# A change to a kernel

A Trainium2 kernel in Tile for eight cores. Each change is traced through the code before it is run; then its result is given, and at the end why.

## The inputs

From the reference program:

~~~python
D_MODEL = 1024
BATCH = 1
SEQ = 2048
DEPTH = 1
CHUNK = 64
ATTN_HEADS = 16
ATTN_KV_HEADS = 2
HEAD_DIM = 64
WINDOW = 128
WINDOW_CHUNKS = WINDOW // CHUNK
ROPE_THETA = 500000.0
ROT_DIM = HEAD_DIM // 4
SSD_EXPAND = 2
SSD_INNER = SSD_EXPAND * D_MODEL
SSD_HEAD_DIM = 64
SSD_HEADS = SSD_INNER // SSD_HEAD_DIM
SSD_GROUPS = 4
SSD_STATE = 128
CONV_WIDTH = 4
N_BRANCHES = 2
ATTN_Q = ATTN_HEADS * HEAD_DIM
ATTN_KV = ATTN_KV_HEADS * HEAD_DIM
SSD_BC = SSD_GROUPS * SSD_STATE
CONV_DIM = SSD_INNER + 2 * SSD_BC
IN_WIDTHS = (ATTN_Q, ATTN_KV, ATTN_KV, ATTN_Q, SSD_INNER, CONV_DIM, SSD_HEADS, N_BRANCHES * D_MODEL)
IN_DIM = sum(IN_WIDTHS)
DEEPNORM_ALPHA = (2.0 * DEPTH) ** 0.25
DEEPNORM_BETA = (8.0 * DEPTH) ** -0.25
LN_EPS = 1e-5
RMS_EPS = 1e-5
DT_MIN = 1e-3
DT_MAX = 1e-1
kernel_name = 'hybrid_swa_sink_ssd_gated_merge_layer'
_drawn_inputs = setup_float32
def setup_float32(seed: int = 0) -> dict:
    key = jax.random.key(0)
    ks = jax.random.split(key, 20)
    f32 = jnp.float32
    nrm = lambda k, shape, s: jax.random.normal(k, shape, f32) * s
    u = jax.random.uniform(ks[10], (DEPTH, SSD_HEADS), f32)
    dt0 = jnp.exp(u * (math.log(DT_MAX) - math.log(DT_MIN)) + math.log(DT_MIN))
    dt_bias = dt0 + jnp.log(-jnp.expm1(-dt0))
    a_log = jnp.log(jax.random.uniform(ks[11], (DEPTH, SSD_HEADS), f32, 1.0, 16.0))
    return {
        'x': nrm(ks[0], (BATCH, SEQ, D_MODEL), 1.0),
        'c': nrm(ks[1], (BATCH, D_MODEL), 1.0),
        'w_ada': nrm(ks[2], (DEPTH, D_MODEL, 3 * D_MODEL), D_MODEL ** -0.5),
        'b_ada': nrm(ks[3], (DEPTH, 3 * D_MODEL), 0.02),
        'w_in': nrm(ks[4], (DEPTH, D_MODEL, IN_DIM), D_MODEL ** -0.5),
        'b_qkv': nrm(ks[5], (DEPTH, ATTN_Q + 2 * ATTN_KV), 0.02),
        'b_merge': nrm(ks[6], (DEPTH, N_BRANCHES * D_MODEL), 0.02),
        'attn_sinks': nrm(ks[7], (DEPTH, ATTN_HEADS), 1.0),
        'conv_w': nrm(ks[8], (DEPTH, CONV_WIDTH, CONV_DIM), CONV_WIDTH ** -0.5),
        'conv_b': nrm(ks[9], (DEPTH, CONV_DIM), 0.02),
        'dt_bias': dt_bias,
        'a_log': a_log,
        'd_skip': 1.0 + nrm(ks[12], (DEPTH, SSD_HEADS), 0.1),
        'ssd_norm_w': 1.0 + nrm(ks[13], (DEPTH, SSD_INNER), 0.1),
        'w_branch_attn': nrm(ks[14], (DEPTH, ATTN_Q, D_MODEL), ATTN_Q ** -0.5 * DEEPNORM_BETA),
        'w_branch_ssd': nrm(ks[15], (DEPTH, SSD_INNER, D_MODEL), SSD_INNER ** -0.5 * DEEPNORM_BETA),
        'w_out': nrm(ks[16], (DEPTH, D_MODEL, D_MODEL), D_MODEL ** -0.5 * DEEPNORM_BETA),
        'ln_g': 1.0 + nrm(ks[17], (DEPTH, D_MODEL), 0.1),
        'ln_b': nrm(ks[18], (DEPTH, D_MODEL), 0.02),
    }
def setup_float32(seed=0):
    import zlib
    import numpy as np
    out = dict(_drawn_inputs(seed))
    spreads = {}
    factors = {'b_ada': 8.0,
     'b_qkv': 37.167,
     'b_merge': 8.0,
     'attn_sinks': 34.538,
     'conv_b': 8.0,
     'd_skip': 8.0,
     'ssd_norm_w': 5.277,
     'ln_b': 2.925}
    for name, (base, spread) in spreads.items():
        noise = np.random.default_rng([zlib.crc32(name.encode()), seed]).standard_normal(out[name].shape)
        drawn = base * np.exp(spread * noise) if base else spread * noise
        out[name] = __import__('jax').numpy.asarray(drawn.astype(out[name].dtype))
    for name, factor in factors.items():
        out[name] = (out[name] * factor).astype(out[name].dtype)
    return out
def setup_inputs():
    return {k: jnp.asarray(v).astype(jnp.bfloat16) for k, v in setup_float32(0).items()}
~~~

## The kernel

This version passes the check below. Parts that the changes do not touch are left out, as marked.

~~~python
import math
import numpy as np
import concourse.bass as bass
from concourse.replica_groups import get_cc_xor_peer_info
from concourse import mybir
BF = mybir.dt.bfloat16
F32 = mybir.dt.float32
ACTF = mybir.ActivationFunctionType
ALU = mybir.AluOpType
AX = mybir.AxisListType
D = 1024
C_Q, C_K, C_V, C_GA, C_Z, C_X, C_DT, C_MG = 0, 1024, 1152, 1280, 2304, 4352, 7424, 7456
ALPHA = 2.0 ** 0.25
LN_EPS = 1e-5
RMS_EPS = 1e-5
ALL = [list(range(8))]
def input_shard_spec():
    ax = ("core_a", "core_b", "hbm")
    return {"w_ada": (None, None, ax), "b_ada": (None, ax)}
def _consts():
    import ml_dtypes
    i = np.arange(128)
    ident = (i[:, None] == i[None, :]).astype(np.float32)
    triu = (i[:, None] <= i[None, :]).astype(np.float32)
    low = (i[:, None] > i[None, :]).astype(np.float32)
# ... lines 26 to 36 left out
def kernel(tc, ins, outs):
    nc = tc.nc
    out = outs[0]
    V, S, G, T = nc.vector, nc.scalar, nc.gpsimd, nc.tensor
# ... lines 41 to 47 left out
    with ExitStack() as es:
        cp = es.enter_context(tc.tile_pool(name="const", bufs=1))
        wp = es.enter_context(tc.tile_pool(name="wstream", bufs=4))
        rp = es.enter_context(tc.tile_pool(name="rot", bufs=2))
        pg = es.enter_context(tc.tile_pool(name="psg", bufs=4, space=bass.MemoryType.PSUM))
        pw = es.enter_context(tc.tile_pool(name="psw", bufs=2, space=bass.MemoryType.PSUM))
        def pst(shape, dt=F32, name="g"):
            return pg.tile(shape, dt, name=name, tag="g")
        def psw(shape, dt=F32, name="w"):
            return pw.tile(shape, dt, name=name, tag="w")
        A = nc.scalar.dma_start
        Y = nc.sync.dma_start
        c_sb = cp.tile([128, 8], BF, name="c_sb")
        bada = cp.tile([1, 384], BF, name="bada")
        wada = cp.tile([128, 8, 384], BF, name="wada", tag="s_wada")
        cm = cp.tile([128, 384], BF, name="cm")
        xr = cp.tile([128, 3, D], BF, name="xr")
        rows1 = cp.tile([120, 128], BF, name="rows1")
        rows2 = cp.tile([32, 128], BF, name="rows2")
        bqkv = cp.tile([128, 1280], BF, name="bqkv")
        hp = cp.tile([128, 2, 32], BF, name="hp")
        flg = cp.tile([128, 2], F32, name="flg")
        cs = cp.tile([128, 4, 2, 16], F32, name="cs")
        wdt = cp.tile([128, 8, 32], BF, name="wdt")
# ... lines 72 to 76 left out
        tw = cp.tile([128, 1], F32, name="tw")
# ... lines 78 to 80 left out
        tc.add_manual_dep(
# ... lines 82 to 85 left out
        nhalf = cp.tile([128, 8], F32, name="nhalf")
        G.memset(nhalf[:], -0.5)
        G.dma_start(out=rows1[0:96, :], in_=ins["conv_w"][0].rearrange("k (f c) -> (k f) c", c=128))
        G.dma_start(out=rows1[96:120, :], in_=ins["conv_b"][0].rearrange("(f c) -> f c", c=128))
        warm = cp.tile([128, 1], F32, name="warm")
# ... lines 91 to 95 left out
        G.dma_start(out=flg[:], in_=flags_d[bass.ds(pid * 128, 128), :])
        Y(out=rows2[0:16, :], in_=ins["b_merge"][0].rearrange("(f c) -> f c", c=128))
        Y(out=rows2[16:32, :], in_=ins["ssd_norm_w"][0].rearrange("(f c) -> f c", c=128))
        ident, triu, low = cm[:, 0:128], cm[:, 128:256], cm[:, 256:384]
        def wtile(src, n=512, after=None, parts=1):
            w = wp.tile([128, 8, 512], BF, name="wchunk", tag="w")
            for i in range(parts):
                cl = slice(i * n // parts, (i + 1) * n // parts)
                d = nc.sync.dma_start(out=w[:, :, cl], in_=src[:, cl].rearrange("(k p) n -> p k n", p=128))
                if after is None:
                    continue
                tc.add_manual_dep(
                    d.ins, after.ins.name,
                    mybir.DependencyInfo(mybir.DependencyClass.Sync, mybir.DependencyReason.DATA),
                    reason="weights queue behind the ada exchange")
            return w
        def wload(c0, n=512, after=None, parts=1):
            return wtile(w_in[0, :, c0:c0 + n], n, after, parts)
        ones = cp.tile([128, 128], BF, name="ones")
        V.memset(ones[:], 1.0)
        hot = cp.tile([128, 512], BF, name="hot")
        V.memset(hot[:], 0.0)
        ps_hot = pst([128, 512], name="ps_hot")
        def warm_pe(n, src):
            for _ in range(n):
                T.matmul(ps_hot[:], ones[:], src, start=True, stop=True)
        warm_pe(8, hot[:])
        two = cp.tile([1, 1], BF, name="two")
        V.memset(two[:], 2.0)
        def after(a, b, why):
            tc.add_manual_dep(
                a.ins, b.ins.name,
                mybir.DependencyInfo(mybir.DependencyClass.NoSync, mybir.DependencyReason.DATA), reason=why)
        tc_ = cp.tile([128, 8], F32, name="tc_")
        sc = cp.tile([128, 8], BF, name="sc")
        ps_ada = [pst([128, 1], name="ps_ada") for _ in range(3)]
        mine = cp.tile([128, 3], F32, name="mine")
        with tc.high_priority():
            S.activation(tc_[:], c_sb[:], ACTF.Tanh, scale=0.5)
            sc_i = V.scalar_tensor_tensor(sc[:], tc_[:], 1.0, c_sb[:], op0=ALU.add, op1=ALU.mult)
            for h in range(2):
                for i in range(3):
                    isl = slice(i * 128, (i + 1) * 128)
                    for k in range(4 * h, 4 * h + 4):
                        T.matmul(ps_ada[i][:], wada[:, k, isl], sc[:, k:k + 1], start=(k == 0), stop=False)
                    if h == 1:
                        ada_i = T.matmul(ps_ada[i][:], bada[:, isl], two[:], start=False, stop=True)
            for i in range(3):
                mine_i = V.tensor_scalar(mine[:, i:i + 1], ps_ada[i][:], 0.5, None, op0=ALU.mult)
        after(T.matmul(ps_hot[:], ones[:], wada[:, 0:2, 0:256], start=True, stop=True), ada_i, "the ada exchange first")
        warm_pe(6, wada[:, 0:2, 0:256])
        every = cp.tile([128, 8, 3], F32, name="every")
# ... lines 148 to 152 left out
        xn = cp.tile([128, 3, D], BF, name="xn", tag="s_xn")
        st = cp.tile([128, 3, 2, 6], F32, name="st")
        mv = cp.tile([128, 3, 2], F32, name="mv")
        rs = cp.tile([128, 3], F32, name="rs")
        rows = [slice(64, 128), slice(0, 128), slice(0, 128)]
        def root(t):
            r = rows[t]
            g = G.tensor_tensor(rs[r, t:t + 1], rs[r, t:t + 1], nhalf[r, 0:1], op=ALU.pow)
            after(g, sent_i, "the ada exchange first")
            return g
        eps = cp.tile([128, 1], F32, name="eps")
        V.memset(eps[:], LN_EPS)
        sx = cp.tile([128, 3], F32, name="sx")
        jk = rp.tile([128, D], BF, name="jk", tag="th", bufs=2)
        S.activation(jk[:], xr[:, 1, :], ACTF.Copy, accum_out=sx[:, 0:1])
        S.activation(mv[:, 1, 0:1], sx[:, 0:1], ACTF.Copy, scale=1.0 / D)
        S.activation(sx[:, 1:2], sx[:, 0:1], ACTF.Copy, scale=-1.0 / (D * 32))
        jk = rp.tile([128, D], BF, name="jk", tag="th", bufs=2)
        S.activation(jk[:], xr[:, 1, :], ACTF.Square, scale=1.0 / 32, bias=sx[:, 1:2], accum_out=sx[:, 2:3])
        S.activation(rs[:, 1:2], sx[:, 2:3], ACTF.Identity, bias=eps[:, 0:1])
        warm_pe(5, jk[:, 0:512])
        def stats(t, prev):
            r = rows[t]
            for hh in range(2):
                b = V.bn_stats(st[r, t, hh, :], xr[r, t, hh * 512:(hh + 1) * 512])
                after(b, prev, "the ada exchange and the earlier tile first")
                b0 = b if hh == 0 else b0
            V.bn_aggr(mv[r, t, :], st[r, t, :, :].rearrange("p a b -> p (a b)"))
            return V.tensor_scalar(rs[r, t:t + 1], mv[r, t, 1:2], LN_EPS, None, op0=ALU.add), b0
        eps2_i, gate_i = stats(2, mine_i)
        p2_i = root(2)
# ... lines 184 to 188 left out
        for t in (2, 1, 0):
            r = rows[t]
            xn_i = V.tensor_scalar(xn[r, t, :], xr[r, t, :], mv[r, t, 0:1], rs[r, t:t + 1], op0=ALU.subtract, op1=ALU.mult)
        psr = pst([128, 120], BF, name="psr")
        T.transpose(psr[:], rows1[:], ident[0:120, 0:120])
        wcf = cp.tile([128, 120], F32, name="wcf")
        S.activation(wcf[:], psr[:], ACTF.Copy, scale=0.5)
        psr2 = pst([128, 32], BF, name="psr2")
        T.transpose(psr2[:], rows2[:], ident[0:32, 0:32])
        bmg = cp.tile([128, 16], F32, name="bmg")
        S.activation(bmg[:], psr2[:, 0:16], ACTF.Copy, scale=0.5)
        nwf = cp.tile([128, 16], F32, name="nwf")
        S.copy(nwf[:], psr2[:, 16:32])
        nw = cp.tile([128, 16], BF, name="nw")
        S.copy(nw[:], psr2[:, 16:32])
        hT = cp.tile([128, 8, 384], BF, name="hT")
        xps = [
            psw([128, 2, 512], BF, name="xps") if kk < 2 else pst([128, 2, 512], BF, name="xps") for kk in range(4)]
        for t in (2, 1, 0):
            r = rows[t]
            for k in range(8):
                T.transpose(xps[k // 2][:, k % 2, t * 128 + r.start:(t + 1) * 128], xn[r, t, k * 128:(k + 1) * 128], ident[r, r])
        ss = cp.tile([128, 16], F32, name="ss")
        adf = every[:].rearrange("p r i -> p (r i)")
        V.tensor_scalar(ss[:, 8:16], adf[:, 8:16], 1.0, None, op0=ALU.add)
        korder = (0, 4, 1, 2, 5, 3, 6, 7)
        for k in korder:
# ... lines 216 to 218 left out
            else:
                S.activation(hT[:, k, 64:384], src, ACTF.Identity, bias=adf[:, k:k + 1], scale=ss[:, 8 + k:9 + k])
            mask_i = V.tensor_scalar(hT[:, k, 125:128], hT[:, k, 125:128], flg[:, 0:1], None, op0=ALU.mult)
        hp2 = cp.tile([128, 2, 32], BF, name="hp2")
        d = G.dma_start(out=hp2[:, 0, :], in_=ins["d_skip"][0:1, :].broadcast_to([128, 32]))
        after(d, mask_i, "the norm first")
        d = G.dma_start(out=hp2[:, 1, 0:16], in_=ins["attn_sinks"][0:1, :].broadcast_to([128, 16]))
        after(d, mask_i, "the norm first")
        for i in range(2):
            d = G.dma_start(out=cs[:, 2 * i:2 * i + 2], in_=rope_d[bass.ds(pid * 256 + 64 + i * 64, 256), :].rearrange("(t p) (a b) -> p t a b", p=128, a=2))
            after(d, mask_i, "the norm first")
        def xbc_proj(w, j, f=None, eng=None, dst=None):
            p = pst([128, 259], name="ps_u")
            for i, k in enumerate(korder):
                T.matmul(p[:], w[:, k, j * 128:(j + 1) * 128], hT[:, k, 125:384], start=(i == 0), stop=(i == 7))
            u = rp.tile([128, 260], BF, name="u", tag="u", bufs=8)
            S.copy(u[:, 0:259], p[:])
            if f is None:
                return u
            acc = rp.tile([128, 256], F32, name="acc", tag="acc", bufs=4)
            S.activation(acc[:], p[:, 0:256], ACTF.Identity, scale=wcf[:, f:f + 1], bias=wcf[:, 96 + f:97 + f])
            for k in range(1, 4):
                (eng or V).scalar_tensor_tensor(acc[:], u[:, k:k + 256], wcf[:, k * 24 + f:k * 24 + f + 1], acc[:], op0=ALU.mult, op1=ALU.add)
            th = rp.tile([128, 512], F32, name="th", tag="th", bufs=2)
            S.activation(th[:, 0:256], acc[:], ACTF.Tanh)
            if dst is not None:
                V.scalar_tensor_tensor(dst, th[:, 0:256], 1.0, acc[:], op0=ALU.add, op1=ALU.mult)
                return None
            xT = rp.tile([128, 256], BF, name="xT", tag="xT", bufs=8)
            V.scalar_tensor_tensor(xT[:], th[:, 0:256], 1.0, acc[:], op0=ALU.add, op1=ALU.mult)
            return xT
        BT = cp.tile([128, 4, 256], BF, name="BT")
        CT = cp.tile([128, 4, 256], BF, name="CT")
        dtr = cp.tile([128, 2, 32], F32, name="dtr")
        ea = cp.tile([128, 32], F32, name="ea")
        dab = cp.tile([128, 2, 32], F32, name="dab")
        dt = cp.tile([128, 2, 32], F32, name="dt")
        adt = cp.tile([128, 2, 32], BF, name="adt")
        E = cp.tile([128, 8, 32], F32, name="E")
        W = cp.tile([128, 3, 32], F32, name="W")
        def dt_stage1():
            for t in range(2):
                for i, k in enumerate(korder):
                    T.matmul(ps_dt[:, t, 0:32], hT[:, k, 128 + t * 128:256 + t * 128], wdt[:, k, :], start=(i == 0), stop=(i == 7))
            V.tensor_tensor(dtr[:], ps_dt[:, :, 0:32], hp[:, 0:1, :].broadcast_to([128, 2, 32]), op=ALU.add)
            S.activation(ea[:], hp[:, 1, :], ACTF.Exp)
            S.activation(dab[:], dtr[:], ACTF.Abs)
            S.activation(dab[:], dab[:], ACTF.Exp, scale=-1.0)
            S.activation(dab[:], dab[:], ACTF.Ln, bias=1.0)
            V.scalar_tensor_tensor(dt[:], dtr[:], 0.0, dab[:], op0=ALU.max, op1=ALU.add)
            V.scalar_tensor_tensor(adt[:], dt[:], -1.0, ea[:].unsqueeze(1).broadcast_to([128, 2, 32]), op0=ALU.mult, op1=ALU.mult)
        def dt_stage2():
            ps_c = pst([128, 8, 32], name="ps_c")
            prog = [
                [(triu, 0)], [(triu, 1)], [(low, 0)], [(low, 1)],
                [(triu, 1), (ones[:], 0)], [(low, 0), (ones[:], 1)], [(ones[:], 0)], [(ones[:], 0), (ones[:], 1)],
            ]
            for i, terms in enumerate(prog):
                for j, (m, t) in enumerate(terms):
                    T.matmul(ps_c[:, i, :], m, adt[:, t, :], start=(j == 0), stop=(j == len(terms) - 1))
            S.activation(E[:], ps_c[:], ACTF.Exp)
            V.tensor_tensor(W[:, 0, :], dt[:, 0, :], E[:, 2, :], op=ALU.mult)
            V.tensor_tensor(W[:, 1, :], dt[:, 0, :], E[:, 5, :], op=ALU.mult)
            V.tensor_tensor(W[:, 2, :], dt[:, 1, :], E[:, 3, :], op=ALU.mult)
        tm = cp.tile([128, 16, 256], BF, name="tm")
        wM = []
        def mg_load():
            wM.append(wload(C_MG + len(wM) * 512, after=anchor if not wM else None))
        def mg_proj(fs):
            for f in fs:
                p = pst([128, 256], name="ps_mg")
                for k in range(8):
                    T.matmul(p[:], wM[f // 4][:, k, f % 4 * 128:(f % 4 + 1) * 128], hT[:, k, 128:384], start=(k == 0), stop=(k == 7))
                S.activation(tm[:, f, :], p[:], ACTF.Tanh, scale=0.5, bias=bmg[:, f:f + 1])
        anchor = gate_i
        wB = wload(C_X + 2048, after=anchor, parts=2)
        wC = wload(C_X + 2560, after=anchor)
        mg_load()
        wX = [wload(C_X, after=anchor)]
        ps_dt = pst([128, 2, 256], name="ps_dt")
        for _ in range(3):
            T.matmul(ps_dt[:], ident, xn[:, 2, 0:512], start=True, stop=True)
        dt_stage1()
        for i in range(8):
# ... lines 303 to 308 left out
        for j in range(4):
            us[0].append(xbc_proj(wX[0], j, j))
            if j == 0:
                mg_proj([3])
        xs = cp.tile([128, 2, 2048], BF, name="xs", tag="s_xs")
        xw0 = cp.tile([128, 2048], BF, name="xw0", tag="s_xw0")
        send1 = cp.tile([128, 8, 264], BF, name="send1", tag="s_send1")
        yd = cp.tile([128, 2, 2048], BF, name="yd", tag="s_yd")
        def bc(ap, n=64):
            return ap.unsqueeze(2).broadcast_to([128, ap.shape[1], n])
        def hview(ap):
            return ap.rearrange("p (h c) -> p h c", c=64)
        def xs_tok(g, us4):
            p = pst([128, 2, 512], BF, name="ps_xt")
            for j in range(4):
                for t in range(2):
                    T.transpose(p[:, t, j * 128:(j + 1) * 128], us4[j][:, t * 128:(t + 1) * 128], ident)
            S.copy(xs[:, :, g * 512:(g + 1) * 512], p[:])
        def mklh(g, t, eng):
            lh = rp.tile([128, 8, 128], BF, name="lh", tag="lh", bufs=3)
            eng.tensor_tensor(lh[:], low.unsqueeze(1).broadcast_to([128, 8, 128]), bc(adt[:, t, g * 8:g * 8 + 8], 128), op=ALU.mult)
            return lh
        def decay(g, t, lh):
            pd = psw([128, 8, 128], name="ps_df")
            for h in range(8):
                T.matmul(pd[:, h, :], lh[:, h, :], triu, start=True, stop=True)
            dec = rp.tile([128, 8, 128], BF, name="dec", tag="dec", bufs=2)
            S.activation(dec[:], pd[:], ACTF.Exp)
            M = rp.tile([128, 8, 128], BF, name="M", tag="M", bufs=2)
            V.tensor_tensor(M[:], dec[:], cbm[:, t, g, :].unsqueeze(1).broadcast_to([128, 8, 128]), op=ALU.mult)
            return M
        def xscaled(g):
            hs = slice(g * 8, g * 8 + 8)
            xsg = [hview(xs[:, t, g * 512:(g + 1) * 512]) for t in range(2)]
            wt, xd = [], []
            for t in range(2):
                xt = rp.tile([128, 512], BF, name="xwt", tag="xwt", bufs=3)
                V.tensor_tensor(hview(xt[:]), xsg[t], bc(W[:, 1 + t, hs]), op=ALU.mult)
                xdt = rp.tile([128, 512], BF, name="xdt", tag="xdt", bufs=2)
                G.tensor_tensor(hview(xdt[:]), xsg[t], bc(dt[:, t, hs]), op=ALU.mult)
                wt.append(xt)
                xd.append(xdt)
            return wt, xd
        def state(g, wt):
            p = pst([128, 512], name="ps_st")
            for t in range(2):
                T.matmul(p[:], Bt[:, t, g, :], wt[t][:], start=(t == 0), stop=(t == 1))
            return S.copy(send1[:, 2 * g:2 * g + 2, 0:256], p[:].rearrange("p (a b) -> p a b", a=2))
        def ydiag(g, t, M, xdt):
            p = pst([128, 512], name="ps_yd")
            for h in range(8):
                T.matmul(p[:, h * 64:(h + 1) * 64], M[:, h, :], xdt[:, h * 64:(h + 1) * 64], start=True, stop=True)
            S.copy(yd[:, t, g * 512:(g + 1) * 512], p[:])
        lhs = {0: [mklh(0, t, G) for t in range(2)]}
        Bt = cp.tile([128, 2, 4, 128], BF, name="Bt")
        for t in range(2):
            p = pst([128, 4, 128], BF, name="ps_bt")
            for g in range(4):
                T.transpose(p[:, g, :], BT[:, g, t * 128:(t + 1) * 128], ident)
            S.copy(Bt[:, t, :, :], p[:])
        cbm = cp.tile([128, 2, 4, 128], BF, name="cbm")
        cbx = cp.tile([128, 4, 128], BF, name="cbx")
        for t in range(2):
            p = pst([128, 4, 128], name="ps_cb")
            for g in range(4):
                T.matmul(p[:, g, :], BT[:, g, t * 128:(t + 1) * 128], CT[:, g, t * 128:(t + 1) * 128], start=True, stop=True)
            V.tensor_tensor(cbm[:, t, :, :], p[:], triu.unsqueeze(1).broadcast_to([128, 4, 128]), op=ALU.mult)
        p = pst([128, 4, 128], name="ps_cb")
        for g in range(4):
            T.matmul(p[:, g, :], BT[:, g, 0:128], CT[:, g, 128:256], start=True, stop=True)
        S.copy(cbx[:], p[:])
        def rope(psv, dst, t, nh, dup=False):
            ex = (lambda ap: ap.unsqueeze(2).broadcast_to([128, nh, 2, ap.shape[2]])) if dup else (lambda ap: ap)
            m1 = rp.tile([128, 8, 16], F32, name="m1", tag="m1", bufs=2)
            m2 = rp.tile([128, 8, 16], F32, name="m2", tag="m2", bufs=2)
            V.tensor_tensor(m1[:, 0:nh, :], psv, cs[:, t, 0:1, :].broadcast_to([128, nh, 16]), op=ALU.mult)
            V.tensor_tensor(m2[:, 0:nh, :], psv, cs[:, t, 1:2, :].broadcast_to([128, nh, 16]), op=ALU.mult)
            a1, a2, b1, b2 = m1[:, 0:nh, 0:8], m1[:, 0:nh, 8:16], m2[:, 0:nh, 0:8], m2[:, 0:nh, 8:16]
            lo, hi = (dst[:, :, :, 0:8], dst[:, :, :, 8:16]) if dup else (dst[:, :, 0:8], dst[:, :, 8:16])
            V.tensor_tensor(lo, ex(a1), ex(b2), op=ALU.subtract)
            V.tensor_tensor(hi, ex(a2), ex(b1), op=ALU.add)
        kT = cp.tile([128, 2, 320], BF, name="kT")
        vw = cp.tile([128, 4, 128], BF, name="vw")
        kds = []
        kwin = [(64, 0, 0), (192, 1, 2), (256, 3, 3)]
        def kv_proj():
            for t0, ti, wi in kwin:
                p = pst([128, 256], name="ps_k")
                T.matmul(p[:], ones[0:1, :], bqkv[0:1, 1024:1280], start=True, stop=False)
                for k in range(8):
                    T.matmul(p[:], hT[:, k, t0:t0 + 128], wkv[:, k, 0:256], start=False, stop=(k == 7))
                kd = rp.tile([128, 2, 2, 64], BF, name="kd", tag="kd", bufs=3)
                pv = p[:, 0:128].rearrange("p (g d) -> p g d", g=2)
                S.copy(kd[:, :, :, 16:64], pv[:, :, 16:64].unsqueeze(2).broadcast_to([128, 2, 2, 48]))
                S.copy(vw[:, wi, :], p[:, 128:256])
                rope(pv[:, :, 0:16], kd, ti, 2, dup=True)
                kds.append(kd)
                if wi == 0:
                    S.copy(vw[0:64, 1, :], p[64:128, 128:256])
                elif wi == 2:
                    S.copy(vw[64:128, 1, :], p[0:64, 128:256])
        qsb = []
        def q_part(hh, t):
            if hh == 0:
                qsb.append(rp.tile([128, D], BF, name="qsb", tag="lh", bufs=3))
            w = wq[hh]
            p = pst([128, 512], name="ps_q")
            bias = bqkv[:, hh * 512:(hh + 1) * 512]
            for k in range(8):
                T.matmul(p[:], hT[:, k, 128 + t * 128:256 + t * 128], w[:, k, :], start=(k == 0), stop=(k == 7))
            pv = p[:].rearrange("p (h d) -> p h d", d=64)
            qv = qsb[t][:, hh * 512:(hh + 1) * 512].rearrange("p (h d) -> p h d", d=64)
            bv = bias.rearrange("p (h d) -> p h d", d=64)
            m0 = rp.tile([128, 8, 16], F32, name="m0", tag="m0", bufs=2)
            V.tensor_tensor(m0[:], pv[:, :, 0:16], bv[:, :, 0:16], op=ALU.add)
            V.tensor_tensor(qv[:, :, 16:64], pv[:, :, 16:64], bv[:, :, 16:64], op=ALU.add)
            rope(m0[:], qv, t + 2, 8)
        gb = cp.tile([128, D], BF, name="gb")
        gcol = cp.tile([128, 8], BF, name="gcol")
        grow = nc.dram_tensor("grow", [8, 128], BF)
        for g in range(4):
            if g == 2:
                after(V.tensor_scalar(gcol[:], adf[:, 16:24], 0.25 / ALPHA, None, op0=ALU.mult), late_i, "load late")
                d = Y(out=bqkv[:], in_=ins["b_qkv"][0:1, :].broadcast_to([128, 1280]))
                after(d, late_i, "load late")
                Y(out=grow[:, :].rearrange("r p -> p r"), in_=gcol[:])
            if g < 3:
                wX.append(wload(C_X + (g + 1) * 512))
                if g < 2:
                    mg_load()
            else:
                wkv = wload(C_K, 256)
                wq = [wload(C_Q), wload(C_Q + 512)]
            Ms = [decay(g, t, lhs[g][t]) for t in range(2)]
            nxt = []
            if g < 3:
                nxt += [xbc_proj(wX[g + 1], j, 4 * g + 4 + j) for j in range(2)]
            if g == 3:
                kv_proj()
                q_part(0, 0)
            xs_tok(g, us.pop(g))
            wt, xd = xscaled(g)
            if g < 3:
                if g < 2:
                    mg_proj(range(4 * g + 4, 4 * g + 6))
                nxt += [xbc_proj(wX[g + 1], j, 4 * g + 4 + j) for j in range(2, 4)]
                us[g + 1] = nxt
                lhs[g + 1] = [mklh(g + 1, t, G) for t in range(2)]
            else:
                q_part(0, 1)
            late_i = state(g, wt)
            if g < 2:
                mg_proj(range(4 * g + 6, 4 * g + 8))
            for t in range(2):
                ydiag(g, t, Ms[t], xd[t])
            if g == 3:
                V.tensor_copy(send1[:, :, 256:264].bitcast(F32), E[:, 7, :].rearrange("p (d h) -> p d h", d=8))
        for g in range(4):
            gs = slice(g * 512, (g + 1) * 512)
            G.tensor_tensor(hview(xw0[:, gs]), hview(xs[:, 0, gs]), bc(W[:, 0, g * 8:g * 8 + 8]), op=ALU.mult)
        recv1 = cp.tile([128, 8, 264], BF, name="recv1", tag="s_recv1")
        with tc.collective(replica_groups=ALL, shared_outs=[recv1[:]], sems=1) as cc:
            (recv,) = cc.sems
            inc = cc.remote_dma_broadcast_einops(recv1[:], send1[:], remote_sem=recv, rearrange="R P S F -> S P R F")
            cc.wait_inc(recv, inc, acquire=[recv1[:]])
        for t in range(2):
            q_part(1, t)
        for tt in range(3):
            p2 = pst([128, 2, 128], BF, name="ps_kt")
            for g in range(2):
                T.transpose(p2[:, g, :], kds[tt][:, g, :, :].rearrange("p a d -> p (a d)"), ident)
            t0 = kwin[tt][0]
            S.copy(kT[:, :, t0 - 64:t0 + 64], p2[:])
        qT = cp.tile([128, 2, 8, 128], BF, name="qT", tag="s_qT")
        ga = cp.tile([128, 8, 256], BF, name="ga", tag="s_ga")
        wga = {}
        def ga_proj(cchunk, js=range(4)):
            if cchunk not in wga:
                wga[cchunk] = wload(C_GA + cchunk * 512)
            w = wga[cchunk]
            for j in js:
                p = pst([128, 256], name="ps_ga")
                for k in range(8):
                    T.matmul(p[:], w[:, k, j * 128:(j + 1) * 128], hT[:, k, 128:384], start=(k == 0), stop=(k == 7))
                th = rp.tile([128, 512], F32, name="th", tag="th", bufs=2)
                S.activation(th[:, 0:256], p[:], ACTF.Tanh, scale=0.5)
                V.scalar_tensor_tensor(ga[:, cchunk * 4 + j, :], th[:, 0:256], 1.0, p[:], op0=ALU.add, op1=ALU.mult)
        ga_proj(0)
        for t in range(2):
            p = pst([128, 8, 128], BF, name="ps_qt")
            for j in range(8):
                T.transpose(p[:, j, :], qsb[t][:, j * 128:(j + 1) * 128], ident)
            (S.copy if t else V.tensor_copy)(qT[:, t, :, :], p[:])
        send2 = cp.tile([128, 8, 256], BF, name="send2", tag="s_wada")
        cur = cp.tile([128, 256], F32, name="cur")
        after(G.memset(cur[:], 0.0), late_i, "load late")
        after(G.memset(send2[:, 0, :], 0.0), late_i, "load late")
        for j in range(7):
            dj = recv1[:, j, 256:264].bitcast(F32)
            G.tensor_tensor(hview(cur[:]), hview(cur[:]), bc(dj), op=ALU.mult)
            G.tensor_tensor(cur[:], cur[:], recv1[:, j, 0:256], op=ALU.add)
            scan_i = G.tensor_copy(send2[:, j + 1, :], cur[:])
        recv2 = cp.tile([128, 8, 256], BF, name="recv2", tag="s_recv2")
        with tc.collective(replica_groups=ALL, shared_outs=[recv2[:]], sems=1) as cc:
            (recv,) = cc.sems
            inc = cc.remote_dma_broadcast_einops(recv2[:], send2[:], remote_sem=recv, rearrange="R P S F -> S P R F")
            cc.wait_inc(recv, inc, acquire=[recv2[:]])
        Y(out=gb[:], in_=grow[:, :].flatten().unsqueeze(0).broadcast_to([128, D]))
        wo = cp.tile([128, 8, D], BF, name="wo")
        for hh in range(2):
            d = nc.sync.dma_start(out=wo[:, :, hh * 512:(hh + 1) * 512], in_=ins["w_out"][0, :, hh * 512:(hh + 1) * 512].rearrange("(k p) n -> p k n", p=128))
            tc.add_manual_dep(
                d.ins, late_i.ins.name,
                mybir.DependencyInfo(mybir.DependencyClass.Sync, mybir.DependencyReason.DATA),
                reason="load late")
        sz = cp.tile([128, 2, 2048], BF, name="sz", tag="s_xn")
        def z_proj(g):
            w = wload(C_Z + g * 512)
            gs = slice(g * 512, (g + 1) * 512)
            for t in range(2):
                p = pst([128, 512], name="ps_z")
                for k in range(8):
                    T.matmul(p[:], hT[:, k, 128 + t * 128:256 + t * 128], w[:, k, :], start=(k == 0), stop=(k == 7))
                th = rp.tile([128, 512], F32, name="th", tag="th", bufs=2)
                S.activation(th[:], p[:], ACTF.Tanh, scale=0.5)
                V.scalar_tensor_tensor(sz[:, t, gs], th[:], 1.0, p[:], op0=ALU.add, op1=ALU.mult)
        yaT = cp.tile([128, 8, 256], BF, name="yaT")
        sink = hp2[:, 1, 0:16].rearrange("p (j e) -> p e j", e=2)
        nsink = cp.tile([128, 2, 8], F32, name="nsink")
        after(V.tensor_scalar(nsink[:], sink, -1.0, None, op0=ALU.mult), late_i, "load late")
        mx = cp.tile([128, 2, 2, 8], F32, name="mx")
        nm = cp.tile([128, 2, 2, 8], F32, name="nm")
        den = cp.tile([128, 2, 2, 8], F32, name="den")
        esk = cp.tile([128, 2, 2, 8], F32, name="esk")
        def scores(t):
            ps = [psw([128, 8, 128], name="ps_s") for _ in range(2)]
            for j in range(8):
                for e in range(2):
                    for c in range(2):
                        T.matmul(
                            ps[e][64 * c:64 * c + 64, j, :], qT[64 * e:64 * e + 64, t, j, 64 * c:64 * c + 64],
                            kT[64 * e:64 * e + 64, j // 4, t * 128 + c * 64:128 + t * 128 + c * 64], start=True, stop=True)
            return ps
        def softmax(t, e, p):
            if t == 0:
                V.tensor_scalar(p[0:64, :, 0:64], p[0:64, :, 0:64], flg[0:64, 1:2], None, op0=ALU.add)
            m, n, d, k_ = mx[:, t, e, :], nm[:, t, e, :], den[:, t, e, :], esk[:, t, e, :]
            V.tensor_reduce(m, p[:], axis=AX.X, op=ALU.max)
            V.scalar_tensor_tensor(n, m, -0.125, nsink[:, e, :], op0=ALU.mult, op1=ALU.min)
            P = rp.tile([128, 8, 128], BF, name="P", tag="dec", bufs=2)
            for j in range(8):
                S.activation(P[:, j, :], p[:, j, :], ACTF.Exp, scale=0.125, bias=nm[:, t, e, j:j + 1], accum_out=den[:, t, e, j:j + 1])
            V.tensor_tensor(k_, sink[:, e, :], n, op=ALU.add)
            S.activation(k_, k_, ACTF.Exp)
            V.tensor_tensor(d, d, k_, op=ALU.add)
            V.reciprocal(d, d)
            (V if t == 0 else G).tensor_tensor(P[:], P[:], d.unsqueeze(2).broadcast_to([128, 8, 128]), op=ALU.mult)
            return P
        def ptrans(P, eng):
            p2 = pst([128, 8, 128], BF, name="ps_pt")
            for j in range(8):
                T.transpose(p2[:, j, :], P[:, j, :], ident)
            pt = rp.tile([128, 8, 128], BF, name="PT", tag="lh", bufs=3)
            (S.copy if eng is S else V.tensor_copy)(pt[:], p2[:])
            return pt
        def attv(t, PT):
            p = psw([128, 8, 128], name="ps_av")
            for g in range(2):
                for c in range(2):
                    for e in range(2):
                        T.matmul(
                            p[64 * e:64 * e + 64, 4 * g:4 * g + 4, 64 * c:64 * c + 64], vw[:, 2 * t + c, 64 * g:64 * g + 64],
                            PT[e][:, 4 * g:4 * g + 4, 64 * c:64 * c + 64], start=True, stop=True)
            return V.tensor_tensor(yaT[:, :, t * 128:(t + 1) * 128], p[:], ga[:, :, t * 128:(t + 1) * 128], op=ALU.mult)
        def gate_factors(g):
            gs = slice(g * 512, (g + 1) * 512)
            for t in range(2):
                G.tensor_tensor(yd[:, t, gs], yd[:, t, gs], xs[:, t, gs], op=ALU.add)
                V.tensor_tensor(yd[:, t, gs], yd[:, t, gs], sz[:, t, gs], op=ALU.mult)
                after(G.tensor_tensor(hview(sz[:, t, gs]), hview(sz[:, t, gs]), bc(E[:, t, g * 8:g * 8 + 8]), op=ALU.mult), scan_i, "the scan first")
        r2f = recv2[:].rearrange("p a b -> p (a b)")
        init1 = cp.tile([128, 2048], BF, name="init1", tag="s_send1")
        ssq = cp.tile([128, 2, 4], F32, name="ssq")
        rr = cp.tile([128, 2, 4], F32, name="rr")
        def ssd_off(t, g):
            gs = slice(g * 512, (g + 1) * 512)
            p = pst([128, 512], name="ps_off")
            if t == 0:
                T.matmul(p[:], CT[:, g, 0:128], r2f[:, gs], start=True, stop=True)
            else:
                T.matmul(p[:], CT[:, g, 128:256], init1[:, gs], start=True, stop=False)
                T.matmul(p[:], cbx[:, g, :], xw0[:, gs], start=False, stop=True)
            V.tensor_tensor(sz[:, t, gs], p[:], sz[:, t, gs], op=ALU.mult)
            V.tensor_tensor(sz[:, t, gs], sz[:, t, gs], yd[:, t, gs], op=ALU.add)
            junk = rp.tile([128, 512], BF, name="junk", tag="junk", bufs=1)
            S.activation(junk[:], sz[:, t, gs], ACTF.Square, accum_out=ssq[:, t, g:g + 1])
        def ssd_rms(t):
            V.tensor_scalar(rr[:, t, :], ssq[:, t, :], 1.0 / 2048, RMS_EPS, op0=ALU.mult, op1=ALU.add)
            pi = G.tensor_tensor(rr[:, t, :], rr[:, t, :], nhalf[:, 0:4], op=ALU.pow)
            for g in range(4):
                gs = slice(g * 512, (g + 1) * 512)
                V.tensor_scalar(sz[:, t, gs], sz[:, t, gs], rr[:, t, g:g + 1], None, op0=ALU.mult)
            return pi
        def ssd_trans(t):
            for g2 in range(2):
                p = pst([128, 8, 128], BF, name="ps_yt")
                for j in range(8):
                    T.transpose(p[:, j, :], sz[:, t, g2 * 1024 + j * 128:g2 * 1024 + (j + 1) * 128], ident)
                if g2 == 0:
                    V.tensor_tensor(ysT[:, 0:8, t * 128:(t + 1) * 128], p[:], nw[:, 0:8].unsqueeze(2).broadcast_to([128, 8, 128]), op=ALU.mult)
                else:
                    for j in range(8):
                        S.activation(ysT[:, 8 + j, t * 128:(t + 1) * 128], p[:, j, :], ACTF.Copy, scale=nwf[:, 8 + j:9 + j])
        for g in range(4):
            for t in range(2):
                xv = hview(xs[:, t, g * 512:(g + 1) * 512])
                G.tensor_tensor(xv, xv, bc(hp2[:, 0, g * 8:g * 8 + 8]), op=ALU.mult)
        sc0 = scores(0)
        P00 = softmax(0, 0, sc0[0])
# ... lines 628 to 651 left out
        ssd_off(0, 2)
        G.tensor_tensor(hview(init1[:]), hview(r2f), bc(E[:, 6, :]), op=ALU.mult)
        ssd_off(0, 3)
        ysT = cp.tile([128, 16, 256], BF, name="ysT", tag="s_xs")
        m1t = cp.tile([128, 8, 256], BF, name="m1t", tag="s_recv1")
        wba = [wtile(ins["w_branch_attn"][0, :, q4 * 512:(q4 + 1) * 512]) for q4 in range(2)]
        wbs = {}
        def attn_branch(q4, js=range(4)):
            for j in js:
                f = q4 * 4 + j
                p = pst([128, 256], name="ps_a")
                for k in range(8):
                    T.matmul(p[:], wba[q4][:, k, j * 128:(j + 1) * 128], yaT[:, k, :], start=(k == 0), stop=(k == 7))
                V.scalar_tensor_tensor(m1t[:, f, :], tm[:, f, :], 1.0, p[:], op0=ALU.add, op1=ALU.mult)
# ... lines 666 to 674 left out
        lngb = cp.tile([128, 2, D], BF, name="lngb")
# ... lines 676 to 681 left out
        mT = cp.tile([128, 8, 256], BF, name="mT", tag="s_qT")
        def ssd_branch(t, q4, j0=0, nj=4):
            ts = slice(t * 128, (t + 1) * 128)
            p = pst([128, nj, 128], name="ps_b")
            for j in range(j0, j0 + nj):
                for k in range(16):
                    T.matmul(p[:, j - j0, :], wbs[q4, k // 8][:, k % 8, j * 128:(j + 1) * 128], ysT[:, k, ts], start=(k == 0), stop=(k == 15))
            f0 = q4 * 4 + j0
            ms = rp.tile([128, nj, 128], F32, name="ms", tag="th", bufs=2)
            V.scalar_tensor_tensor(ms[:], tm[:, 8 + f0:8 + f0 + nj, ts], 1.0, p[:], op0=ALU.add, op1=ALU.mult)
            V.tensor_tensor(mT[:, f0:f0 + nj, ts], ms[:], m1t[:, f0:f0 + nj, ts], op=ALU.add)
        def out_tile(t):
            ps = [pst([128, 512], name="ps_o"), pst([128, 256], name="ps_o"), psw([128, 256], name="ps_o")]
            st2 = rp.tile([128, 3, 6], F32, name="st2", tag="st2", bufs=2)
            mv2 = rp.tile([128, 2], F32, name="mv2", tag="mv2", bufs=2)
            rs2 = rp.tile([128, 2], F32, name="rs2", tag="rs2", bufs=2)
            reg = [(0, 512), (512, 768), (768, 1024)]
            def acc(i, ks):
                c0, c1 = reg[i]
                o_ = ps[i][:]
                res = t == 1 and i > 0
                if ks[0] == 0 and res:
                    T.matmul(o_, ident, xr[:, 1 + t, c0:c1], start=True, stop=False)
                for k in ks:
                    T.matmul(o_, mT[:, k, t * 128:(t + 1) * 128], wo[:, k, c0:c1], start=(k == 0 and not res), stop=(k == 7))
                if ks[-1] == 7:
                    if not res:
                        V.tensor_tensor(o_, o_, xr[:, 1 + t, c0:c1], op=ALU.add)
                    V.bn_stats(st2[:, i, :], o_)
# ... lines 711 to 717 left out
            os_ = [rp.tile([128, n], BF, name="o", tag=f"o{t}", bufs=D // n) for _ in range(D // n)]
# ... lines 719 to 729 left out
            for arm in tc.SwitchCoreId([mybir.EngineType.Pool, mybir.EngineType.SP] + [mybir.EngineType.Activation] * t, n=128):
# ... lines 731 to 737 left out
                else:
                    def incr(ranks):
                        return sum(
                            get_cc_xor_peer_info(arm.logical ^ r, r, node_id_4=arm.node_id_4).peer_dma_mask.bit_count()
                            for r in ranks)
# ... lines 743 to 747 left out
                    for pi, (r0, r1, q) in enumerate(parts):
                        for c0, _, sem, buf in orecv[t]:
                            cc.wait_inc(cc.sems[sem[pi]], incr(range(r0, r1)), acquire=[buf[:, r0:r1, :]])
                            q.dma_start(out=view[:, r0:r1, t, c0:c0 + n], in_=buf[:, r0:r1, :])
        view = out[0].rearrange("(r t p) f -> p r t f", t=2, p=128)
# ... lines 753 to 758 left out
        orecv = [
            [(i * 512, 512, (i, i), cp.tile([128, 8, 512], BF, name=f"or0{i}", tag=tg)) for i, tg in enumerate(["s_yd", "s_xn"])],
            [(i * 256, 256, (2 + i, 6 + i), cp.tile([128, 8, 256], BF, name=f"or1{i}", tag=tg)) for i, tg in enumerate(["s_xw0", "s_ga", "s_recv2", "s_send1"])],
# ... lines 762 to 768 left out
~~~

## The check

Each version is built for the chip and then run in the instruction-level simulator with its race detector on. The run must end, and the outputs must be finite and agree with the reference within bounds. A version can fail by a data race, a semaphore race, a deadlock, NaN or inf, wrong values, a read of memory that it has not written, or a refusal by the build. The simulator fills memory that was never written with NaN and refuses most reads of bytes that still belong to an earlier tile. Tile gives a tile its slot at its first write; tiles of one tag take their slots in the order in which the code first writes them, while other ready work may be reordered; a deadlock over slots is found when the kernel is built.

## Change 1, to the kernel above

~~~diff
--- before.py
+++ after.py
@@ -256,6 +256,11 @@
         adt = cp.tile([128, 2, 32], BF, name="adt")
         E = cp.tile([128, 8, 32], F32, name="E")
         W = cp.tile([128, 3, 32], F32, name="W")
+        lr = cp.tile([128, 2, 16, 128], BF, name="lr", tag="s_wo")
+        G.memset(lr[:], 1.0)
+        af = cp.tile([32, 256], F32, name="af")
+        a6 = cp.tile([32, 6, 256], BF, name="a6")
+        arow = nc.dram_tensor("arow", [32, 6 * 256], BF)
         def dt_stage1():
             for t in range(2):
                 for i, k in enumerate(korder):
@@ -276,7 +281,23 @@
             for i, terms in enumerate(prog):
                 for j, (m, t) in enumerate(terms):
                     T.matmul(ps_c[:, i, :], m, adt[:, t, :], start=(j == 0), stop=(j == len(terms) - 1))
+            ps_a = pst([32, 2, 128], name="ps_at")
+            for t in range(2):
+                T.matmul(ps_a[:, t, :], adt[:, t, :], triu, start=True, stop=True)
             S.activation(E[:], ps_c[:], ACTF.Exp)
+            S.copy(af[:], ps_a[:].rearrange("p t l -> p (t l)"))
+            G.tensor_copy(a6[:, 3, :], af[:])
+            G.tensor_tensor(af[:], af[:], a6[:, 3, :], op=ALU.subtract)
+            G.tensor_copy(a6[:, 4, :], af[:])
+            G.tensor_tensor(a6[:, 5, :], af[:], a6[:, 4, :], op=ALU.subtract)
+            G.tensor_scalar(a6[:, 0:3, :], a6[:, 3:6, :], -1.0, None, op0=ALU.mult)
+            G.dma_start(out=arow[:, :], in_=a6[:].rearrange("p r f -> p (r f)"))
+            av = arow[:, :].rearrange("(q e) (r t l) -> e t r q l", e=2, r=6, t=2)
+            for i in range(4):
+                for side, r0, q0 in ((0, 3, 0), (1, 0, 3)):
+                    G.dma_start(
+                        out=lr[32 * i + r0:32 * i + r0 + 3, side, :, :],
+                        in_=av[i % 2, i // 2, q0:q0 + 3])
             V.tensor_tensor(W[:, 0, :], dt[:, 0, :], E[:, 2, :], op=ALU.mult)
             V.tensor_tensor(W[:, 1, :], dt[:, 0, :], E[:, 5, :], op=ALU.mult)
             V.tensor_tensor(W[:, 2, :], dt[:, 1, :], E[:, 3, :], op=ALU.mult)
@@ -324,19 +345,21 @@
                 for t in range(2):
                     T.transpose(p[:, t, j * 128:(j + 1) * 128], us4[j][:, t * 128:(t + 1) * 128], ident)
             S.copy(xs[:, :, g * 512:(g + 1) * 512], p[:])
-        def mklh(g, t, eng):
-            lh = rp.tile([128, 8, 128], BF, name="lh", tag="lh", bufs=3)
-            eng.tensor_tensor(lh[:], low.unsqueeze(1).broadcast_to([128, 8, 128]), bc(adt[:, t, g * 8:g * 8 + 8], 128), op=ALU.mult)
-            return lh
-        def decay(g, t, lh):
-            pd = psw([128, 8, 128], name="ps_df")
-            for h in range(8):
-                T.matmul(pd[:, h, :], lh[:, h, :], triu, start=True, stop=True)
-            dec = rp.tile([128, 8, 128], BF, name="dec", tag="dec", bufs=2)
-            S.activation(dec[:], pd[:], ACTF.Exp)
-            M = rp.tile([128, 8, 128], BF, name="M", tag="M", bufs=2)
-            V.tensor_tensor(M[:], dec[:], cbm[:, t, g, :].unsqueeze(1).broadcast_to([128, 8, 128]), op=ALU.mult)
-            return M
+        def decay(g):
+            pd = [psw([128, 8, 128], name="ps_df") for _ in range(2)]
+            for jl in range(4):
+                for i in range(4):
+                    r = slice(32 * i, 32 * i + 6)
+                    T.matmul(pd[i // 2][:, i % 2 * 4 + jl, :], lr[r, 0, g * 4 + jl, :], lr[r, 1, g * 4 + jl, :], start=True, stop=True)
+            Ms = []
+            for t in range(2):
+                dec = rp.tile([128, 8, 128], BF, name="dec", tag="dec", bufs=2)
+                S.activation(dec[:], pd[t][:], ACTF.Exp)
+                G.tensor_scalar(dec[:], dec[:], 1.0, None, op0=ALU.min)
+                M = rp.tile([128, 8, 128], BF, name="M", tag="M", bufs=2)
+                V.tensor_tensor(M[:], dec[:], cbm[:, t, g, :].unsqueeze(1).broadcast_to([128, 8, 128]), op=ALU.mult)
+                Ms.append(M)
+            return Ms
         def xscaled(g):
             hs = slice(g * 8, g * 8 + 8)
             xsg = [hview(xs[:, t, g * 512:(g + 1) * 512]) for t in range(2)]
@@ -357,9 +380,8 @@
         def ydiag(g, t, M, xdt):
             p = pst([128, 512], name="ps_yd")
             for h in range(8):
-                T.matmul(p[:, h * 64:(h + 1) * 64], M[:, h, :], xdt[:, h * 64:(h + 1) * 64], start=True, stop=True)
+                T.matmul(p[:, h * 64:(h + 1) * 64], M[:, h % 2 * 4 + h // 2, :], xdt[:, h * 64:(h + 1) * 64], start=True, stop=True)
             S.copy(yd[:, t, g * 512:(g + 1) * 512], p[:])
-        lhs = {0: [mklh(0, t, G) for t in range(2)]}
         Bt = cp.tile([128, 2, 4, 128], BF, name="Bt")
         for t in range(2):
             p = pst([128, 4, 128], BF, name="ps_bt")
@@ -439,7 +461,7 @@
             else:
                 wkv = wload(C_K, 256)
                 wq = [wload(C_Q), wload(C_Q + 512)]
-            Ms = [decay(g, t, lhs[g][t]) for t in range(2)]
+            Ms = decay(g)
             nxt = []
             if g < 3:
                 nxt += [xbc_proj(wX[g + 1], j, 4 * g + 4 + j) for j in range(2)]
@@ -453,7 +475,6 @@
                     mg_proj(range(4 * g + 4, 4 * g + 6))
                 nxt += [xbc_proj(wX[g + 1], j, 4 * g + 4 + j) for j in range(2, 4)]
                 us[g + 1] = nxt
-                lhs[g + 1] = [mklh(g + 1, t, G) for t in range(2)]
             else:
                 q_part(0, 1)
             late_i = state(g, wt)
@@ -514,7 +535,7 @@
             inc = cc.remote_dma_broadcast_einops(recv2[:], send2[:], remote_sem=recv, rearrange="R P S F -> S P R F")
             cc.wait_inc(recv, inc, acquire=[recv2[:]])
         Y(out=gb[:], in_=grow[:, :].flatten().unsqueeze(0).broadcast_to([128, D]))
-        wo = cp.tile([128, 8, D], BF, name="wo")
+        wo = cp.tile([128, 8, D], BF, name="wo", tag="s_wo")
         for hh in range(2):
             d = nc.sync.dma_start(out=wo[:, :, hh * 512:(hh + 1) * 512], in_=ins["w_out"][0, :, hh * 512:(hh + 1) * 512].rearrange("(k p) n -> p k n", p=128))
             tc.add_manual_dep(
~~~

### Trace

1. The diff, hunk by hunk.
 - Hunk 1 adds `lr` [128,2,16,128] BF under tag "s_wo", a G memset of it, `af`, `a6` and the DRAM tensor `arow`.
 - Hunk 2 adds to `dt_stage2` the PSUM tile `ps_a` (tag "g"), G arithmetic on `af` and `a6`, one store to `arow` and eight loads into `lr`.
 - Hunk 3 removes `mklh` and rewrites `decay(g)`: two `psw` tiles, sixteen K=6 matmuls, exp, a G min, then M.
 - Hunk 4 changes the index into `M` in `ydiag` and drops `lhs[0]`.
 - Hunks 5 and 6 change the call to `decay` and drop the later `lhs`.
 - Hunk 7 gives `wo` the tag "s_wo".

2. Does space hold? `lr` takes 8192 bytes in a slot already sized 16384 by `wo`. Growth is `af` 1024 plus `a6` 3072, 4096 in all. The printed const tiles, with shared tags at their maximum, come to 126,578 bytes before the change. The wstream pool is 4 x 8192 = 32,768. The rot pool is about 45,808: th 4096, u 4160, acc 4096, xT 4096, lh 6144, dec 4096, M 4096, xwt 3072, xdt 2048, m0/m1/m2 3072, kd 1536, junk 1024, st2/mv2/rs2 176, o0 and o1 4096. The sum is 205,154, and 209,250 after. The Trainium skill (SBUF) gives about 208 KiB, leaving about 3,600 before padding. Tiles in omitted lines, part of `out_tile` among them, cannot be counted, so this stays a small risk.

3. PSUM: "g" is 4 x 1 bank. "w" is 2 x [128,8,128] F32, 4096 bytes or two banks each. That fills all eight banks, as before. `ps_a` is 1024 bytes, in one "g" slot. Its two matmuls write columns 0..127 and 128..255 with start and stop both set, so nothing accumulates across them. `S.copy(af...)` frees the slot.

4. Values of `a6`. `ps_a[h,t,l]` is the sum over k<=l of adt[k,t,h], the prefix A. Row 3 is bf16(A), row 4 the bf16 of the remainder, and row 5 the second remainder: about 24 bits in all. Rows 0..2 are the negatives. All six rows are written before the store, and each G step reads `af` or `a6` after its writer under Tile's tracked dependencies. GpSimd touches only SBUF here; ScalarE reads the PSUM.

5. Index check of `arow`. Row h = 2q+e; column = r*256 + t*128 + l, matching `a6`'s [6,256] with 256 = (t l). `av[i % 2, i // 2, q0:q0+3]` fixes e and t and slices r, so each load is [3,16,128], equal to `lr[32*i+r0:..+3, side, :, :]`. For i=0, side 0 rows 3..5 get -A parts and side 1 rows 0..2 get +A parts. For i=3 they are partitions 99..101 and 96..98, with e=1, t=1. Partitions step through dim 0 alone.

6. Are all six rows written? Side 0 rows 0..2 and side 1 rows 3..5 keep the memset's 1.0. The memset covers every byte of `lr` and precedes the loads; Tile orders the overlapping writes. The loads read `arow` after its store through the same named tensor, which Tile tracks. The call of `dt_stage2` is in lines 303 to 308, left out; if it runs before the g loop, every read has its writer.

7. The matmul gives out[m,n] = sum of lhsT[k,m]*rhs[k,n] = A[n] - A[m]. The old form summed adt over m<k<=n, the same number for n>=m. Only the part below the diagonal differs, and it is handled in step 10.

8. Head order. For jl, i the column is `i % 2 * 4 + jl` and the head is 8g + 2*jl + e. First trip: g=0, jl=0, i=0 gives head 0 at slot 0. Middle: jl=2, i=1 gives head 5 at slot 6, and `h % 2 * 4 + h // 2` = 4+2 = 6. Last: jl=3, i=3 gives local head 7 at slot 7 of `pd[1]`. `cbm` is broadcast over heads, so order does not matter there.

9. Row tiles at 0, 32, 64, 96 run concurrently, and different row tiles may not write one bank at a time (the Trainium skill, PSUM). A slot of 128 fp32 is 512 bytes, so slots 0..3 are bank 0 and 4..7 bank 1. i=0 takes `pd[0]` bank 0, i=1 its bank 1, i=2 `pd[1]` bank 0, i=3 its bank 1. Four row tiles, four banks: no pair collides. Start partitions are legal.

10. Above the diagonal nothing changes; for n<m the value A[n]-A[m] is positive. With ea up to 16 and dt of some tenths, 128 steps can exceed 88, so exp can overflow to inf in `dec`. Does it reach a product? `G.tensor_scalar(dec[:], dec[:], 1.0, None, op0=ALU.min)` comes between exp and the multiply. min(inf,1) is 1, and `cbm` was masked by `triu`, so M gets 0 there. No NaN arises. Inf does exist briefly in `dec`; whether the check objects to a transient value is not printed, as the check's text asks for finite outputs.

11. Slots and queues. `pd` for g+1 waits on the exps of g, which come earlier on ScalarE. dec and M have two buffers for two tiles per g; `ydiag(g)` precedes `decay(g+1)` in code. `wo` waits for the last read of `lr`, in decay(3). That needs no load queued behind `wo`, and the wo loads already wait on `late_i` of state(3). No cycle forms. `qsb` and `PT` keep tag "lh" with three slots and fewer rivals. Removing `mklh` takes no wait that another instruction needs.

12. Weighing. Layout, head order, banks, dependencies and the slot shared with `wo` all close. What remains is the overflow to inf in `dec`, closed as to values by the min line but a possible objection on the way, and the tight space sum. The riskiest new access is the four-row-tile write of `pd`, closed by `pd[i // 2][:, i % 2 * 4 + jl, :]`. The forecast is a pass, with an objection to inf as the leading alternative.

Verdict before the run: it passes the check (chance of passing: 63 in 100).

### Result

The version produced NaN or inf.

~~~text
concourse.bass_interp.WorkerFailure: Worker process crashed during simulation: 1 (exit code 1), 2 (exit code 1), 3 (exit code 1), 4 (exit code 1), 5 (exit code 1), 6 (exit code 1), 7 (exit code 1), 8 (exit code 1)
Worker 1 raised bass_rust.NonfiniteError: dt.float32@ps_df_716_set:[[1024, 128], [1, 1024]]_acted has 7938 nonfinite elements, 6.05621337890625%
(The other workers' errors are in this exception's `raised`, and on stderr.)
~~~

## Trying a fix

Step 10 found it: `ps_df` is `pd`, and 7938 of its 128 x 1024 exponentials (6.056 in 100) are nonfinite as ScalarE produces them, before the GpSimd min. The bound must precede `ACTF.Exp`, on VectorE because `pd` is in PSUM.

~~~diff
--- before.py
+++ after.py
@@ -355,6 +355,6 @@
             for t in range(2):
                 dec = rp.tile([128, 8, 128], BF, name="dec", tag="dec", bufs=2)
+                V.tensor_scalar(pd[t][:], pd[t][:], 0.0, None, op0=ALU.min)
                 S.activation(dec[:], pd[t][:], ACTF.Exp)
-                G.tensor_scalar(dec[:], dec[:], 1.0, None, op0=ALU.min)
                 M = rp.tile([128, 8, 128], BF, name="M", tag="M", bufs=2)
                 V.tensor_tensor(M[:], dec[:], cbm[:, t, g, :].unsqueeze(1).broadcast_to([128, 8, 128]), op=ALU.mult)
~~~

Kept entries have n >= m and exponents at most zero apart from rounding, so the clamp preserves them. Masked ones become exp(0) = 1 and meet zero in `cbm`. No space or slot is added; Tile orders matmul, clamp and exp, and `softmax` already edits a PSUM tile in place. The main risk is a later fault that this stop hid, such as a race on `arow`, on `lr` or on its slot shared with `wo`. Chance of passing: 85 in 100.

The patched version passed the check.

The run confirms the clamp: the check passes on the whole program, so no later fault hid behind the first; the patched version was not run on a chip. The patch cures the fault, since no positive exponent reaches the exp, and adds no order beyond what its data needs. The prefix sums and the row tiles stay. It gives up the min on GpSimd, which becomes a VectorE step between matmul and exp.

## Why change 1 failed

The check counts a nonfinite result of a single ScalarE activation, not only one in the outputs, so a bound on an exponential must come before it. Before the change, `mklh` supplied that bound: its factor `low` left only terms with m < k <= n in the sum, so the exponent was zero for n <= m and never positive, whatever the mask in `cbm` discarded afterwards.

On a chip only the checker objects: the min turns an overflowed value into 1, and the triangular mask in `cbm` makes that entry zero, so by the code no inf reaches `M` (not run).

The trace in hindsight. Step 10 drew the wrong conclusion from a right finding. It set the overflow aside because "the check's text asks for finite outputs". The same text also lists "NaN or inf" among the failures without limiting it to the outputs, so the transient inf should have weighed against a pass.

The size could be estimated too: `a_log` is drawn up to log 16, so `ea` can come close to 16. For such a head, with the `dt` of some tenths that the step assumed, the sum of 128 steps is far above 88. Step 12 then ranked as an alternative what the inputs made very probable.

Of the deciding steps, 8 on the head order and 9 on the four banks hold on recount, and the patched version keeps both arrangements and passes.

To carry over. When a change replaces a masked sum by a difference of prefix sums before an exp, bound the exponent on the discarded side as well; a later min or zero mask does not help if the check inspects the exp's own result.
